# A change to a kernel

A Trainium2 kernel in raw Bass. Each change is traced through the code before it is run; then its result is given, and at the end why.

## The inputs

From the reference program:

~~~python
D_MODEL = 1024
BATCH = 1
SEQ = 512
DEPTH = 2
DEC_BATCH = 8
DEC_SEQ = 8
PAST_LEN = 2048
PAGE_SIZE = 128
N_A_LAYERS = DEPTH // 2
N_B_LAYERS = DEPTH - N_A_LAYERS
GROUP_SIZE = 16
N_GROUPS = D_MODEL // GROUP_SIZE
STATE_DIM = 64
HEAD_DIM = 64
N_Q_HEADS = D_MODEL // HEAD_DIM
N_KV_HEADS = max(1, N_Q_HEADS // 8)
Q_PER_KV = N_Q_HEADS // N_KV_HEADS
WINDOW = 128
WIN_BUF = min(WINDOW, PAST_LEN)
ATTN_SCALE = 1.0 / math.sqrt(HEAD_DIM)
PEER_HEADS = 8
N_KEYS = 128
N_EXPERTS = N_KEYS * N_KEYS
PEER_TOPK = 16
PEER_DKEY = 256
PEER_DHALF = PEER_DKEY // 2
PEER_BLOCK = 128
EPS = 1e-5
kernel_name = 'yoco_s5_swa_sink_peer_step'
~~~

The reference program's inputs, by name, type and shape:

~~~text
x_prompt: float32 [1, 512, 1024]
x_sample: float32 [8, 8, 1024]
state_ssm_re: float32 [1, 8, 64, 64]
state_ssm_im: float32 [1, 8, 64, 64]
cache_k_win: float32 [8, 128, 2, 64]
cache_v_win: float32 [8, 128, 2, 64]
norm_mix: float32 [2, 1024]
norm_ffn: float32 [2, 1024]
norm_kv: float32 [1024]
norm_final: float32 [1024]
ssm_lam_re: float32 [1, 64, 64]
ssm_lam_im: float32 [1, 64, 64]
ssm_log_dt: float32 [1, 64]
ssm_b_re: float32 [1, 64, 64, 16]
ssm_b_im: float32 [1, 64, 64, 16]
ssm_c_re: float32 [1, 64, 16, 64]
ssm_c_im: float32 [1, 64, 16, 64]
ssm_d: float32 [1, 1024]
ssm_w_glu: float32 [1, 1024, 2048]
w_kv: float32 [1024, 256]
w_q: float32 [1, 1024, 1024]
attn_sinks: float32 [1, 16]
w_o: float32 [1, 1024, 1024]
peer_w_q: float32 [2, 1024, 2048]
peer_sub_keys: float32 [2, 8, 2, 128, 128]
peer_u: float32 [2, 16384, 1024]
peer_v: float32 [2, 16384, 1024]
~~~

## The kernel

This version passes the check below. Parts that the changes do not touch are left out, as marked.

~~~python
from contextlib import ExitStack
import concourse.bass as bass
from concourse import mybir
ALU = mybir.AluOpType
ACT = mybir.ActivationFunctionType
AX = mybir.AxisListType
F32 = mybir.dt.float32
BF16 = mybir.dt.bfloat16
I32 = mybir.dt.int32
U32 = mybir.dt.uint32
P = 128
D = 1024
KT = D // P
SEQ, NSEQ, STEPS = 512, 8, 8
TOK = SEQ + NSEQ * STEPS
FULL = SEQ // P
TILES = FULL + 1
LAST = TOK - SEQ
Q = 8
CH = SEQ // Q
NC = CH + NSEQ
# ... lines 22 to 24 left out
HEADS, NKEY, TOPK = 8, 128, 16
QH, KVH, HD = 16, 2, 64
QPK = QH // KVH
WIDE = P + LAST
# ... lines 29 to 35 left out
        self.eng, self.sem, self.n = eng, sem, 0
# ... lines 37 to 45 left out
        self.eng, self.sem, self.n = eng, sem, 0
# ... lines 47 to 56 left out
PAIR_ORDER = (0, 1, 2, 3, 3, 0, 1, 2)
# ... lines 58 to 60 left out
        self.layer, self.group, self.pair, self.tile, self.i = layer, group, pair, tile, i
# ... lines 62 to 70 left out
    for layer in range(2):
# ... lines 72 to 77 left out
SLOT = all_slots()
# ... lines 79 to 89 left out
GLU_STEP = {at: n for n, at in enumerate(GLU_AT)}
# ... lines 91 to 103 left out
    return slice(0, P if q in (24, 25) else 2 * P + LAST * (q // 8 % 2))
# ... lines 105 to 108 left out
        self.tensor, self.scalar, self.vector, self.bank = {}, {}, {}, {}
        self.at = 0
# ... lines 111 to 121 left out
        self.bank[name] = len(self.bank) % 2, len(self.bank) // 2
        self.at = max(self.at, earliest)
# ... lines 124 to 133 left out
    for half in range(2):
# ... lines 135 to 137 left out
    at = TOPK * slot + 1
# ... lines 139 to 149 left out
    return start + len(steps), {i: plan.put(plan.scalar, total + 2 + n, (name + "scale", tile, i))
                                for n, i in enumerate(steps)}
def attend(plan, group):
# ... lines 153 to 155 left out
    if group == 0:
# ... lines 157 to 162 left out
        kt = plan.by_scalar(("kt", 0), 1, kv + 2)
# ... lines 164 to 166 left out
    else:
# ... lines 168 to 171 left out
        kt = plan.by_scalar(("kt", 2), 1, kv + 2)
# ... lines 173 to 195 left out
    for g in range(2):
# ... lines 197 to 199 left out
        if group and g == 0:
# ... lines 201 to 206 left out
            _, scores = softmax_steps(plan, "s", FULL, range(4), peak + 2, free + 2)
# ... lines 208 to 214 left out
        for half in range(2):
# ... lines 216 to 241 left out
def build(nc, io):
    with ExitStack() as ctx:
        def sb(name, shape, dt=F32):
            return ctx.enter_context(nc.sbuf_tensor(name, shape, dt))
        def sem(name):
            return ctx.enter_context(nc.semaphore(name))
# ... lines 248 to 279 left out
        H = area(38400, TILES, D)
# ... lines 281 to 291 left out
        XNA = area(35328, 2, D)
        GAIN = area(37376, D)
        WQ = area(43520, KT, 4 * P)
        KEYS = area(47616, 2, 4, NKEY)
        XTA = area(48640, KT, 2 * P)
        QTS = area(50688, 2, 2, 2 * P + LAST)
        SC = area(51968, 2, NKEY)
        KVN = area(7680, 2 * P)
        MASK = area(7936, 2 * P)
        W = area(13824, KT, D)
        PROBS = W.rearrange("p (t a h) (i n) -> p t a h i n", t=2, a=KVH, h=2, n=P)
        WKV = area(22016, KT, 2 * P)
# ... lines 304 to 308 left out
        GCOL = area(28352, 2, KT)
# ... lines 310 to 330 left out
        rt = sb("rt", [P, TILES, 4])
        ident = sb("ident", [P, P])
# ... lines 333 to 355 left out
        ps = ctx.enter_context(nc.psum_tensor("ps", [P, 8, 512], F32))
# ... lines 357 to 365 left out
        ends_copied, glu_late_in, c_paired = sem("ends_copied"), sem("glu_late_in"), sem("c_paired")
        k_copied, k_kept, pair_cleared = sem("k_copied"), sem("k_kept"), sem("pair_cleared")
        within_ready, within_copied, y_added = sem("within_ready"), sem("within_copied"), sem("y_added")
        turned, turned_out = sem("turned"), sem("turned_out")
        skip_scaled, states_placed = sem("skip_scaled"), sem("states_placed")
        skip_made, k_in, k_ready = sem("skip_made"), [sem(f"k_in{half}") for half in range(2)], sem("k_ready")
        v_ready, v_act = sem("v_ready"), sem("v_act")
        scanned, y_ready, y_out = sem("scanned"), sem("y_ready"), sem("y_out")
# ... lines 374 to 379 stand in the diff
        wqa_in, wkv_in, buf_in, win_out = sem("wqa_in"), sem("wkv_in"), sem("buf_in"), sem("win_out")
        wo_in, mask_in, smask_in, gcol_in = sem("wo_in"), sem("mask_in"), sem("smask_in"), sem("gcol_in")
        y_ready2, y_stored = sem("y_ready2"), sem("y_stored")
        last_ms, last_root = sem("last_ms"), sem("last_root")
        ms_ready, root_ready, x_ready = sem("ms_ready"), sem("root_ready"), sem("x_ready")
        xt_ready, xt_copied, x_cur = sem("xt_ready"), sem("xt_copied"), sem("x_cur")
        turned_q, turned_q_copied = sem("turned_q"), sem("turned_q_copied")
        sc_ready, sc_copied, halved = sem("sc_ready"), sem("sc_copied"), sem("halved")
# ... lines 388 to 413 left out
        def turned_x(tile):
            return XTA if tile < 2 else XTB
# ... lines 416 to 423 left out
        def x_of(n):
            tile = n % TILES
            if tile < 2:
                return tile, XNA[:, tile, :], XTA[:, :, tile * P:(tile + 1) * P]
            at = (tile - 2) * P
            return tile, XNB[:, tile - 2, :], XTB[:, :, at:at + (LAST if tile == FULL else P)]
        def x_rows(tile):
            return XNA[:, tile, :] if tile < 2 else XNB[:, tile - 2, :]
        def columns(tile):
            at = tile % 2 * P if tile < FULL else 2 * P
            return slice(at, at + (P if tile < FULL else LAST))
# ... lines 435 to 439 left out
        def v_copy(copy, r, pairs, ri, g2):
# ... lines 441 to 446 left out
            return copy(dst, src)
        def z_copy(copy, r):
            kt, half = r // 2, r % 2
            steps = slice(4 * half, 4 * half + 4)
            src = ps[:, r % 2, 0:4 * NC].rearrange("p (s c) -> p s c", c=NC)
            copy(ZT[:, kt, 0:SEQ].rearrange("p (a i s) -> p s i a", i=Q, s=Q)[:, steps],
# ... lines 453 to 464 left out
        def _(sp):
# ... lines 466 to 472 left out
            sp.dma_start(ident[:, :], io["ident"]).then_inc(ident_in, 16)
# ... lines 474 to 494 left out
            sp.wait_ge(z_ready, 2 * KT)
            sp.dma_start(WGLU[:, 0:4, :], glu[:, 4:8, :]).then_inc(glu_late_in, 16)
            sp.dma_start(H[:, 0:FULL, :], io["x"][0:SEQ, :].rearrange("(t p) d -> p t d", p=P)).then_inc(h_in, 16)
            sp.dma_start(H[0:LAST, FULL, :], io["x"][SEQ:TOK, :]).then_inc(h_in, 16)
            sp.dma_start(iota[:, :], io["iota"]).then_inc(iota_in, 16)
            sp.dma_start(GAIN, io["gains"][2:3, :].partition_broadcast(P)).then_inc(router_gain_in, 16)
            sp.dma_start(sinks[:, :], io["sinks"]).then_inc(sinks_in, 16)
            def load_pair(n):
                layer, m = n // 8, PAIR_ORDER[n % 8]
# ... lines 504 to 508 left out
                if n % 8 != 4:
                    sp.dma_start(WQ, wq[:, :, 4 * P * m:4 * P * (m + 1)]).then_inc(wq_in, 16)
                sp.dma_start(KEYS[:, n % 2, :, :], io["keys"][layer][:, 4 * m:4 * m + 4, :]).then_inc(wq_in, 16)
# ... lines 512 to 517 left out
            sp.wait_ge(mixed, 8)
            sp.dma_start(H[LAST:P, FULL, :], H[0:LAST, FULL, :]).then_inc(twice, 16)
# ... lines 520 to 526 left out
            sp.wait_ge(x_ready, TILES)
            sp.dma_start(GAIN, io["gains"][3:4, :].partition_broadcast(P)).then_inc(router_gain_in, 16)
# ... lines 529 to 556 left out
            sp.dma_start(H[LAST:P, FULL, :], H[0:LAST, FULL, :]).then_inc(twice, 16)
            sp.dma_start(GAINF, io["gains"][5:6, :].partition_broadcast(P)).then_inc(gainf_in, 16)
            load_pair(13)
            def store(t):
                n = P if t < FULL else LAST
                sp.wait_ge(y_ready2, FINALS.index(t) + 1)
                sp.dma_start(io["y"][t * P:t * P + n, :], H[0:n, t, :]).then_inc(y_stored, 16)
# ... lines 564 to 573 left out
        def _(dve):
            c = Chain(dve, s_dve)
            def mul(out, a, b):
                return dve.tensor_tensor(out, a, b, ALU.mult)
# ... lines 578 to 616 left out
            dve.tensor_scalar(w[:, 4, :], w[:, 4, :], -1.0, PI / 2, ALU.mult, ALU.add).then_inc(angles, 1)
            c(mul(w[:, 8, :], lr, dt))
            exact_exp(mag, w[:, 8, :])
            def spread_of_x(step):
# ... lines 621 to 625 left out
                else:
# ... lines 627 to 631 left out
                    mul(r, r, t).then_inc(spread, 1)
# ... lines 633 to 661 left out
            dve.engine_nop().then_inc(bb_ready, 1)
            n = Q - 1
            tE = TMP[:, 0:PAIRS * n * GS].rearrange("p (q s j) -> p q s j", s=n, j=GS)
            for ri in range(2):
# ... lines 666 to 670 left out
                dve.tensor_tensor(out, out, tE, ALU.add if ri else ALU.subtract).then_inc(e_ready, 1)
# ... lines 672 to 676 left out
            for ri in range(2):
                out = CA[:, ri, :, 1:Q + 1, :]
                c(mul(out, powers(pw, 0, Q + 1)[:, :, 1:Q + 1], over(CRAW[:, ri], Q)))
                c(mul(tC, powers(pw, 1, Q + 1)[:, :, 1:Q + 1], over(CRAW[:, 1 - ri], Q)))
# ... lines 681 to 684 left out
                dve.engine_nop().then_inc(ca_ready, 1)
# ... lines 686 to 694 left out
            def carry(out, now, v_in, power):
# ... lines 696 to 699 left out
                for i in range(2):
                    ins = mul(products[:, i], factor[:, i], now)
                c(ins)
                c(dve.tensor_tensor(out, v_in, products[:, 0], ALU.add))
                dve.tensor_tensor(out[:, 0], out[:, 0], products[:, 1, 1], ALU.subtract)
                c(dve.tensor_tensor(out[:, 1], out[:, 1], products[:, 1, 0], ALU.add))
# ... lines 706 to 717 left out
            dve.engine_nop().then_inc(scanned, 1)
            carry(hs.rearrange("p r b q -> p r q b"), h0.rearrange("p r b q -> p r q b"), V[:, :, :, CH:NC], 1)
            dve.engine_nop().then_inc(state_ready, 2)
            def z_copies(kt):
                dve.wait_ge(z_ready, 2 * kt + 2)
                z_copy(dve.tensor_copy, 2 * kt + 1).then_inc(z_dve, 1)
            dve.wait_ge(within_copied, 2 * PR)
            for r in range(PR):
                dve.wait_ge(y_ready, r + 1)
                for g2 in range(2):
                    kept = within(r)[:, g2]
                    dve.tensor_tensor(kept, y_bank(r, g2), kept, ALU.add).then_inc(y_added, 1)
                if r:
                    z_copies(r - 1)
            z_copies(KT - 1)
            def mean_square(n):
                t, x, _ = x_of(n)
                c(dve.scalar_tensor_tensor(x, H[:, t, :], 1.0, H[:, t, :], ALU.mult, ALU.mult,
                                           accum_out=rt[:, t, 0:1]))
                dve.tensor_scalar(rt[:, t, 0:1], rt[:, t, 0:1], 1.0 / D, EPS, ALU.mult, ALU.add).then_inc(ms_ready, 1)
            def refine(n):
                t, _, _ = x_of(n)
                dve.wait_ge(root_ready, n + 1)
                rsqrt_refined(rt[:, t, 2:3], rt[:, t, 1:2], rt[:, t, 0:1], rt[:, t, 3:4])
# ... lines 742 to 750 stand in the diff
            def mix_half(n):
# ... lines 752 to 758 stand in the diff
            route = Steps(dve, s_route)
            cand, cand2 = (x.rearrange("p a b -> p (a b)") for x in (CAND, CAND2))
            def halves(j, step):
                for i in range(2):
                    sc, sc2, v, at = SC[:, i, :], SC2[:, i, :], top[:, i, :], topi[:, i, :]
                    if step == 0:
                        if i == 0:
                            dve.wait_ge(sc_copied, j + 1)
# ... lines 767 to 783 left out
            def merge(j, step):
                if step == 0:
                    dve.wait_ge(halved, j + 1)
                    route(dve.tensor_tensor(CAND, top[:, 0, :].unsqueeze(2).to_broadcast([P, TOPK, TOPK]),
                                            top[:, 1, :].unsqueeze(1).to_broadcast([P, TOPK, TOPK]), ALU.add))
# ... lines 789 to 801 left out
            def name_experts(j, step):
# ... lines 803 to 810 left out
                elif step == 2:
                    route(mul(EQ, EQ, topi[:, :, :].unsqueeze(2).to_broadcast(full)))
                elif step == 3:
                    route(dve.tensor_reduce(picked[:, :, :], EQ, AX.X, ALU.add))
                else:
                    if j > 3:
                        dve.wait_ge(products, PE_DONE[j - 3])
                    dve.scalar_tensor_tensor(eid[:, j % 4, :], picked[:, 0, :], float(NKEY), picked[:, 1, :],
                                             ALU.mult, ALU.add).then_inc(eid_ready, 1)
# ... lines 820 to 822 left out
            def dot(j, k):
# ... lines 824 to 828 left out
                else:
                    x = x_rows(SLOT[j].tile)
                dve.tensor_tensor_reduce(UROWS[:, g % RING, :], UROWS[:, g % RING, :], x, 1.0, 0.0,
                                         ALU.mult, ALU.add, hp[:, j % 2, k:k + 1]).then_inc(dots, 1)
# ... lines 833 to 839 left out
            def add_row(j, k):
# ... lines 841 to 848 left out
                dve.scalar_tensor_tensor(H[:, t, :], VROWS[:, g % RING, :], av[:, j % 2, k:k + 1], H[:, t, :],
                                         ALU.mult, ALU.add).then_inc(rows_added, 1)
# ... lines 851 to 856 left out
            def final_square(t, n):
                dve.wait_ge(flushed, BLOCKS[max(j for j in range(SLOTS) if SLOT[j].tile == t) + 1])
                c(dve.scalar_tensor_tensor(YSQ[0:n, :], H[0:n, t, :], 1.0, H[0:n, t, :], ALU.mult, ALU.mult,
                                           accum_out=rt[0:n, t, 0:1]))
                dve.tensor_scalar(rt[0:n, t, 0:1], rt[0:n, t, 0:1], 1.0 / D, EPS, ALU.mult, ALU.add).then_inc(last_ms, 1)
# ... lines 862 to 866 left out
            def attention_mean(t):
                dve.wait_ge(a_squares, t + 1)
                dve.tensor_scalar(rt[:, t, 0:1], rt[:, t, 0:1], 1.0 / D, EPS, ALU.mult, ALU.add).then_inc(a_means, 1)
            def attention_refine(t):
# ... lines 871 to 876 left out
                mul(r, r, w).then_inc(a_refined, 1)
            def mask_scores(t, i):
# ... lines 879 to 883 left out
                dve.scalar_tensor_tensor(PROBS[:, t % 2, :, h[0]:2, i, :],
                                         ps[:, bank_of(task), 0:n].rearrange("p (a h n) -> p a h n", a=2, n=P), SCALE,
                                         MASK.rearrange("p (h n) -> p h n", n=P)[:, h[0]:2, :].unsqueeze(1)
                                         .to_broadcast([P, KVH, len(h), P]), ALU.mult, ALU.add).then_inc(emptied_by(task), 1)
# ... lines 888 to 899 left out
            def add_output(t, b):
# ... lines 901 to 903 left out
                dve.tensor_tensor(rows, rows, ps[0:tokens(t), bank_of(task), :], ALU.add).then_inc(emptied_by(task), 1)
            def sample_mask(r):
# ... lines 906 to 908 left out
                dve.scalar_tensor_tensor(SB[:, 2 * r:2 * r + 2, :],
                                         ps[:, bank_of(task), 0:2 * WIDE].rearrange("p (a b) -> p a b", a=2), SCALE,
                                         SMASK[:, 2 * r:2 * r + 2, :], ALU.mult, ALU.add).then_inc(emptied_by(task), 1)
# ... lines 912 to 947 left out
            def between(j, k):
# ... lines 949 to 963 left out
                if j > 0 and k in SLOT[j - 1].dve_rows:
# ... lines 965 to 969 left out
                if j in NORM_IN:
                    n = NORM_IN[j]
                    if k == 2:
                        if n % TILES == FULL:
                            dve.wait_ge(twice, 16 * (n // TILES + 1))
                        if n < TILES:
                            dve.wait_ge(mixed, 2 * n)
# ... lines 977 to 993 left out
            def first_slot(k):
                if k == 7:
                    mix_whole(1)
# ... lines 997 to 1014 left out
            def slots():
# ... lines 1016 to 1020 left out
                for k in SLOT[-1].dve_rows:
                    add_row(SLOTS - 1, k)
                flush(SLOTS - 1)
            def route_first(j):
                for step in range(5):
                    halves(j, step)
                for step in range(5):
                    merge(j, step)
                for step in range(5):
                    name_experts(j, step)
                invert(j)
                for step in range(5):
# ... lines 1033 to 1040 stand in the diff
            normalise(0)
            route_first(0)
            dve.wait_ge(sinks_in, 16)
            slots()
            final_square(3, P)
            final_scale(3, P)
        @block.scalar
        def _(act):
# ... lines 1049 to 1059 left out
            for s in range(Q):
                act.activation(XN[0:NC, :, Q - 1 - s, :], X[0:NC, s, :].rearrange("p (g j) -> p g j", j=GS), ACT.Copy,
                               scale=st[0:NC, 3, s:s + 1]).then_inc(normed, 1)
            act.wait_ge(bb_ready, 1)
            for ri in range(2):
                act.copy(E[:, ri, :, 0:GS], Bb[:, ri]).then_inc(ends_copied, 1)
            def turned_copy(r, out, src):
                act.wait_ge(turned, r + 1)
                act.copy(out, src).then_inc(turned_out, 1)
# ... lines 1069 to 1072 left out
            act.copy(CA[:, 0, :, 0, :], CRAW[:, 0]).then_inc(ends_copied, 1)
            act.activation(CA[:, 1, :, 0, :], CRAW[:, 1], ACT.Copy, scale=-1.0).then_inc(ends_copied, 1)
# ... lines 1075 to 1078 left out
            for ri in range(2):
                for g2 in range(2):
                    rows = slice(SD * g2, SD * g2 + SD)
                    act.activation(CPAIR[rows, ri, :, GS * g2:GS * g2 + GS], CRAW[rows, ri], ACT.Copy,
                                   scale=-1.0 if ri else 1.0).then_inc(c_paired, 1)
            for r, pairs in enumerate(VR):
                act.wait_ge(v_ready, r + 1)
                for ri in range(2):
                    for g2 in range(2):
                        v_copy(act.copy, r, pairs, ri, g2).then_inc(v_act, 1)
            act.wait_ge(ident_in, 16)
            act.wait_ge(skip_scaled, 1)
            for j in range(GS):
                last = act.activation(SKIP[:, :, j], dsk, ACT.Copy, scale=ident[0:GS, j:j + 1])
# ... lines 1093 to 1095 left out
            act.copy(HP[:, :, :, CH:NC], h0.rearrange("p r b q -> p r q b")).then_inc(states_placed, 1)
            for half in range(2):
                act.wait_ge(k_ready, half + 1)
                act.copy(K[:, Q - 1, half * PAIRS:(half + 1) * PAIRS, :],
                         ps[:, 4 + half, :].rearrange("p (g j) -> p g j", j=GS)).then_inc(k_copied, 1)
            for r in range(PR):
                act.wait_ge(within_ready, r + 1)
                for g2 in range(2):
                    act.copy(within(r)[:, g2], y_bank(r, g2)).then_inc(within_copied, 1)
            def z_copies(kt):
                act.wait_ge(z_ready, 2 * kt + 1)
                z_copy(act.copy, 2 * kt).then_inc(z_act, 1)
# ... lines 1108 to 1114 left out
            z_copies(KT - 1)
            def sigmoid(out, source, after, count):
                act.wait_ge(gate_mm, count)
                if after:
                    act.wait_ge(mixed, after)
                act.activation(out, source, ACT.Sigmoid).then_inc(gated, 1)
            def sigmoid_whole(t):
                sigmoid(XNA[:, t, :], ps[:, 3:5, :].rearrange("p a b -> p (a b)") if t else
                        ps[:, 6:8, :].rearrange("p a b -> p (a b)"), 0, t + 1)
            def sigmoid_half(n):
                rows = slice(0, P if 2 + n // 2 < FULL else LAST)
                sigmoid(SG[rows, :], ps[rows, 6, :], n + 2, n + 3)
            def root(n):
                t, _, _ = x_of(n)
                act.wait_ge(ms_ready, n + 1)
                act.activation(rt[:, t, 1:2], rt[:, t, 0:1], ACT.Sqrt).then_inc(root_ready, 1)
            def xt_copy(n):
                _, _, xt = x_of(n)
# ... lines 1133 to 1143 stand in the diff
                if j > 1:
                    act.wait_ge(dots, TOPK * j)
                else:
                    act.wait_ge(gated, 2)
                act.copy(ps[:, 3:5, :].rearrange("p a b -> p (a b)"), x_rows(s.tile)).then_inc(x_cur, 1)
            def sc_copy(j):
# ... lines 1150 to 1156 stand in the diff
                soft(act.activation(lowest[:, j % 2:j % 2 + 1], best_v[:, 0:1], ACT.Copy, scale=-1.0))
                soft.settle()
                if j > 1:
                    act.wait_ge(weights, j - 1)
                act.activation(exps[:, j % 2, :], best_v[:, :], ACT.Exp, bias=lowest[:, j % 2:j % 2 + 1],
                               accum_out=sums[:, j % 2, 0:1]).then_inc(exps_done, 1)
            def gelu(j):
                act.wait_ge(dots, TOPK * (j + 1))
                act.activation(ge[:, j % 2, :], hp[:, j % 2, :], ACT.Gelu).then_inc(gelus, 1)
            def diagonal(j, k):
                s = SLOT[j]
# ... lines 1168 to 1175 left out
                act.activation(DIAG[:, g % 4, :], (fold if s.packed else ident)[:, :], ACT.Copy,
                               scale=av[:, j % 2, k:k + 1]).then_inc(diags, 1)
            def late_copies(tile):
# ... lines 1179 to 1181 left out
                source = ps[:, 5, 0:4 * n].rearrange("p (q h n) -> p q h n", q=2, h=2)
                act.copy(QTS[:, 0, :, columns(tile)], source[:, 0])
                act.copy(QTS[:, 1, :, columns(tile)], source[:, 1]).then_inc(turned_q_copied, 1)
            def copy_turned(name, n, half):
# ... lines 1186 to 1188 left out
                act.copy(turned_x(tile)[:, 4 * half:4 * half + 4, columns(tile)],
                         ps[:, bank_of(task), :].rearrange("p (k n) -> p k n", n=P)[:, :, 0:tokens(tile)])\
                   .then_inc(emptied_by(task), 1)
            def copy_keys_values(t):
# ... lines 1193 to 1195 left out
                if t:
                    await_filled(act, ("kt", t - 1))
                if t == FULL:
                    act.wait_ge(win_out, 48)
                act.copy(KVN[0:n, :], ps[0:n, bank_of(task), 0:2 * P])
                act.copy(VT[0:n, t, :], ps[0:n, bank_of(task), P:2 * P]).then_inc(emptied_by(task), 1)
            def copy_keys(t):
                task = "kt", t
                await_filled(act, task)
                if t == FULL:
                    act.copy(KNT, ps[:, bank_of(task), 0:LAST]).then_inc(emptied_by(task), 1)
                    return
                act.wait_ge(padded, 1)
                for a in range(KVH):
                    rows = slice(a * HD, a * HD + HD)
                    last = act.copy(KZ[rows, a, t * P:(t + 1) * P], ps[rows, bank_of(task), 0:P])
                last.then_inc(emptied_by(task), 1)
            def copy_queries(group, i):
# ... lines 1214 to 1216 left out
                act.copy(QT[:, i, 0:n], ps[:, bank_of(task), 0:n]).then_inc(emptied_by(task), 1)
            def copy_probs(t, i):
# ... lines 1219 to 1222 left out
                act.copy(PROBS[:, t % 2, :, h[0]:2, i, :],
                         ps[:, bank_of(task), 0:n].rearrange("p (a h n) -> p a h n", a=2, n=P)).then_inc(emptied_by(task), 1)
            def copy_weighed(t, r):
                task = "pv", t, r
                await_filled(act, task)
                for a in range(KVH):
                    rows = slice(a * HD, a * HD + HD)
# ... lines 1230 to 1260 left out
            def square(t):
                act.wait_ge(flushed, BLOCKS[max(j for j in range(PER_LAYER) if SLOT[j].tile == t) + 1])
                act.activation(x_rows(t), H[:, t, :], ACT.Square, accum_out=rt[:, t, 0:1]).then_inc(a_squares, 1)
            def attention_root(t):
                act.wait_ge(a_means, t + 1)
                act.activation(rt[:, t, 1:2], rt[:, t, 0:1], ACT.Sqrt).then_inc(a_roots, 1)
            def shrink(t):
                act.wait_ge(a_refined, t + 1)
                act.activation(x_rows(t), H[:, t, :], ACT.Copy, scale=rt[:, t, 2:3]).then_inc(a_x, 1)
            def scale_kv_weights(k):
                act.wait_ge(wkv_in, 16)
                act.wait_ge(gcol_in, 32)
                act.activation(WKV[:, k, :], WKV[:, k, :], ACT.Copy, scale=GCOL[:, 0, k:k + 1]).then_inc(wkv_scaled, 1)
            def scale_query_weights(group, k):
                act.wait_ge(wqa_in, 16 * (group + 1))
                act.wait_ge(gcol_in, 32)
                act.activation(W[:, k, :], W[:, k, :], ACT.Copy, scale=GCOL[:, 1, k:k + 1]).then_inc(wqa_scaled, 1)
# ... lines 1278 to 1305 left out
            def scale_sample_probs(r):
                act.wait_ge(s_inverses, 1)
                for b in (2 * r, 2 * r + 1):
                    act.activation(SB[:, b, :], SB[:, b, :], ACT.Copy, scale=mx[:, 2, 2, b:b + 1]).then_inc(s_probs, 1)
            def attend(name, *at):
# ... lines 1311 to 1342 left out
                elif name == "scale":
# ... lines 1344 to 1348 left out
            def beside(j, k):
                if k == (11 if j == 1 else 9) and j in TURNED_IN:
                    q = TURNED_IN[j]
                    turned_copy_of(q, 0, query_columns(q), turned_before(q, 1))
                if k == 2 and j in COPIED_IN:
                    q = COPIED_IN[j]
                    turned_copy_of(q, 1, query_columns(q), turned_before(q, 2))
# ... lines 1356 to 1369 left out
                if k == 10 and j == 0:
                    root(1)
                    xt_copy(1)
                    for half in range(2):
                        turned_copy_of(0, half, columns(1), half + 5)
                if k == 0 and j == 1:
                    for half in range(2):
                        turned_copy_of(1, half, columns(1), half + 7)
                for step in PLAN.scalar.get((j, k), ()):
                    attend(*step)
            def final_root(t, n):
                act.wait_ge(last_ms, FINALS.index(t) + 1)
                act.activation(rt[0:n, t, 1:2], rt[0:n, t, 0:1], ACT.Sqrt).then_inc(last_root, 1)
            def slots():
                for j in range(SLOTS):
                    if j > 1 and SLOT[j].first:
                        to_psum(j)
                    if j:
                        gelu(j - 1)
                    for k in range(TOPK):
                        if j:
                            diagonal(j - 1, k)
                        beside(j, k)
                gelu(SLOTS - 1)
# ... lines 1394 to 1405 stand in the diff
            to_psum(1)
            act.wait_ge(fold_in, 16)
            slots()
            final_root(3, P)
        @block.tensor
        def _(pe):
            pe.wait_ge(ident_in, 16)
            pe.wait_ge(normed, Q)
            for r, groups in enumerate(UR):
                if r >= 4:
                    pe.wait_ge(turned_out, r - 3)
                for i, g in enumerate(groups):
                    mm = pe.transpose(ps[:, r % 4, i * NC:(i + 1) * NC], XN[0:NC, g, :, :].rearrange("p s j -> p (s j)"), ident[0:NC, 0:NC])
                mm.then_inc(turned, 1)
            pe.wait_ge(ends_copied, 2)
            for r, (ri, q0) in enumerate(WR):
# ... lines 1422 to 1424 left out
                for i in range(4):
                    mm = pe.transpose(ps[:, n % 4, i * P:(i + 1) * P], E[:, ri, q0 + i, :], ident[:, :])
# ... lines 1427 to 1441 left out
            for b in range(2):
# ... lines 1443 to 1449 left out
                pe.matmul(ps[:, 4 + b, :], ident[0:GS, :], SKIP[:, 32 * b:32 * b + 32, :].rearrange("p g j -> p (g j)"),
# ... lines 1451 to 1457 left out
            def turn_z(kt):
                pe.wait_ge(y_out, 2 * kt + 2)
                for r in (2 * kt, 2 * kt + 1):
                    if r > 1:
                        pe.wait_ge(z_dve if r % 2 else z_act, r // 2)
                    for i in range(4):
                        mm = pe.transpose(ps[:, r % 2, i * NC:(i + 1) * NC],
                                          Z[0:NC, 4 * (r % 2) + i, kt * P:(kt + 1) * P], ident[0:NC, 0:NC])
# ... lines 1466 to 1480 left out
            for r in range(PR):
# ... lines 1482 to 1485 left out
                for i in range(8):
                    q, g2 = 4 * r + i // 2, i % 2
                    rows = slice(SD * g2, SD * g2 + SD)
# ... lines 1489 to 1496 left out
            turn_z(KT - 1)
            pe.wait_ge(z_act, KT)
            pe.wait_ge(z_dve, KT)
            pe.wait_ge(glu_in, 16)
            def gate_part(t, bank, b, at, kt):
                n = P if t < FULL else LAST
                return pe.matmul(ps[0:n, bank, :], ZT[:, kt, t * P:t * P + n],
                                 WGLU[:, (kt + 4) % KT, at + 512 * b:at + 512 * (b + 1)], start=(kt == 0), stop=(kt == KT - 1))
            def gate_bank(t, bank, b, at):
                for kt in range(KT):
                    mm = gate_part(t, bank, b, at, kt)
                return mm
            def xt(n, parts):
                _, x, _ = x_of(n)
                if 0 in parts:
                    pe.wait_ge(x_ready, n + 1)
                    if n:
                        pe.wait_ge(xt_copied, n)
                for k in parts:
# ... lines 1516 to 1529 stand in the diff
                if k == 0:
                    await_both(pe, "xt", TILES + tile)
                    pe.wait_ge(turned_q_copied, 56 if tile == 3 else 57)
                n = tokens(tile)
                at = columns(tile)
                for m in (2 * k, 2 * k + 1):
                    part, kt = divmod(m, KT)
                    mm = pe.matmul(ps[:, 5, part * n:(part + 1) * n], WQ[:, kt, part * P:(part + 1) * P],
                                   XTB[:, kt, at], start=(kt == 0), stop=(kt == KT - 1))
                if k == TOPK - 1:
                    mm.then_inc(turned_q, 1)
            def scores(j):
                s = SLOT[j]
                pe.wait_ge(turned_q_copied, turned_by(j))
                if j:
                    pe.wait_ge(sc_copied, j)
                at = columns(s.tile)
                for n, q in enumerate(s.heads):
                    rows = slice(n * LAST, n * LAST + LAST) if s.packed else slice(0, P)
                    for i in range(2):
                        mm = pe.matmul(ps[rows, 2, i * P:(i + 1) * P], QTS[:, q % 2, i, at],
                                       KEYS[:, q // 2 % 2, q % 2 * 2 + i, :], start=True, stop=True)
                mm.then_inc(sc_ready, 1)
            def add_product(j, k):
                s = SLOT[j]
# ... lines 1555 to 1574 left out
            def turn(name, n, half, piece):
                task = (name, n, half)
                bank = begin(task, piece)
                if piece == 0:
                    if name == "ax":
                        pe.wait_ge(a_x, n + 1)
                    else:
                        pe.wait_ge(x_ready, n + 1)
                        pe.wait_ge(mixed, 8)
                for i in (2 * piece, 2 * piece + 1):
                    k = 4 * half + i
                    mm = pe.transpose(ps[:, bank, i * P:(i + 1) * P], x_rows(n % TILES)[:, k * P:(k + 1) * P], ident[:, :])
                end(mm, task, piece == 1)
            def keys_values(t, piece):
                task = "kv", t
                bank = begin(task, piece)
                if piece == 0:
                    await_both(pe, "ax", t)
                    pe.wait_ge(wkv_scaled, KT)
                for k in (2 * piece, 2 * piece + 1):
                    mm = pe.matmul(ps[0:tokens(t), bank, 0:2 * P], turned_x(t)[:, k, columns(t)], WKV[:, k, :],
                                   start=(k == 0), stop=(k == KT - 1))
                end(mm, task, piece == 3)
            def turn_keys(t):
                task = "kt", t
                bank = begin(task, 0)
                await_emptied(pe, ("kv", t))
                end(pe.transpose(ps[:, bank, 0:P], KVN[:, 0:P], ident[:, :]), task, True)
            def attention_queries(group, i, piece):
                task = "q", group, i
                bank = begin(task, piece)
                if piece == 0:
                    await_both(pe, "ax", FULL if group else 1)
                    pe.wait_ge(wqa_scaled, KT * (group + 1))
# ... lines 1609 to 1613 left out
            def attention_scores(t, i):
# ... lines 1615 to 1617 left out
                await_emptied(pe, ("kt", t))
# ... lines 1619 to 1664 left out
            def sample_scores(r):
# ... lines 1666 to 1669 left out
                await_emptied(pe, ("kt", FULL))
# ... lines 1671 to 1695 left out
            def attend(name, *at):
                if name in ("xt", "ax"):
# ... lines 1698 to 1700 left out
                elif name == "kt":
# ... lines 1702 to 1720 left out
            def beside(j, k):
                if k == 0 and j == 1:
                    for half in range(2):
                        queries(1, half, columns(1), 6 + half, range(KT))
                    scores(2)
                places = FIRST_QUERY_AT if j == 1 else QUERY_AT
                if j in TURNED_IN and k in places:
                    q = TURNED_IN[j]
                    if k == places[0]:
                        if q < 8:
                            pe.wait_ge(xt_copied, 2)
                        else:
                            await_both(pe, "xt", {1: FULL, 2: TILES + 1, 3: TILES + (2 if q < 26 else FULL)}[q // 8])
                    half, first = divmod(2 * places.index(k), KT)
                    queries(q, half, query_columns(q), turned_before(q, half), range(first, first + 2))
                if j in LATE_IN:
                    late_queries(LATE_IN[j], k)
                if k == 4 and 0 < j < SLOTS - 2:
                    scores(j + 2)
                if (j, k) in GLU_STEP:
                    n, kt = divmod(GLU_STEP[j, k], KT)
                    n, value = divmod(n, 2)
                    if kt == 0:
                        pe.wait_ge(mixed if value else gated, n + 2)
                    mm = gate_part(2 + n // 2, 7 if value else 6, n % 2, 0 if value else D, kt)
                    if kt == KT - 1:
                        mm.then_inc(value_ready if value else gate_mm, 1)
# ... lines 1748 to 1755 left out
                for k in range(TOPK):
                    add_product(SLOTS - 1, k)
            banks = [(6 + b, b, D) for b in range(2)] + [(b, b, 0) for b in range(2)]
            for bank, b, at in banks:
                for kt in range(4):
                    gate_part(0, bank, b, at, kt)
            pe.wait_ge(glu_late_in, 16)
# ... lines 1763 to 1778 stand in the diff
                mm = gate_bank(1, b, b, 0)
            mm.then_inc(value_ready, 1)
            pe.wait_ge(gated, 2)
            xt(1, range(KT))
            pe.wait_ge(xt_copied, 2)
            for half in range(2):
                queries(0, half, columns(1), half + 4, range(KT))
            slots()
        @block.gpsimd
        def _(pool):
            pool.wait_ge(gain_in, 16)
            pool.wait_ge(b_in, 16)
            for g2 in range(2):
                rows = slice(SD * g2, SD * g2 + SD)
# ... lines 1793 to 1802 left out
            for half in range(2):
                pool.wait_ge(k_ready, half + 1)
                groups = slice(half * PAIRS, (half + 1) * PAIRS)
# ... lines 1806 to 1808 left out
            def gather_u(j, k):
# ... lines 1810 to 1814 left out
                pool.indirect_dma_start(UROWS[:, g % RING, :], None, io[f"peer_u{SLOT[j].layer}"],
                                        bass.IndirectOffsetOnAxis(ap=eid[:, j % 4, k:k + 1], axis=0))\
                    .then_inc(u_in[g % RING], 16)
            def gather_v(j, k):
                g = TOPK * j + k
                if g >= RING:
                    before, row = divmod(g - RING, TOPK)
                    if row in SLOT[before].rows:
                        pool.wait_ge(products, PE_DONE[before] + SLOT[before].rows.index(row) + 1)
                    else:
                        pool.wait_ge(rows_added, DVE_DONE[before] + SLOT[before].dve_rows.index(row) + 1)
                pool.indirect_dma_start(VROWS[:, g % RING, :], None, io[f"peer_v{SLOT[j].layer}"],
# ... lines 1827 to 1835 left out
def _laid_out(inp):
# ... lines 1837 to 1841 left out
    x = np.concatenate([f["x_prompt"].reshape(SEQ, D), f["x_sample"].reshape(TOK - SEQ, D)])
    lam = [f["ssm_lam_re"][0], f["ssm_lam_im"][0], np.broadcast_to(f["ssm_log_dt"][0][:, None], (G, SD))]
    row, col = np.arange(P)[:, None], np.arange(2 * P)[None, :]
    seen = (row + P - col >= 0) & (row + P - col < P)
    masks = np.concatenate([np.where(seen & (col >= P), 0.0, NEG), np.where(seen, 0.0, NEG)], 1).astype(np.float32)
    step, b, col = (row % STEPS)[:, :, None], np.arange(NSEQ)[None, :, None], np.arange(WIDE)[None, None, :]
    new = col - P
    seen = np.where(new < 0, step + P - col < P, (new // STEPS == b) & (new % STEPS <= step))
# ... lines 1850 to 1901 left out
~~~

## The check

Each version is built for the chip and then run in the instruction-level simulator with its race detector on. The run must end, and the outputs must be finite and agree with the reference within bounds. A version can fail by a data race, a semaphore race, a deadlock, NaN or inf, wrong values, a read of memory that it has not written, or a refusal by the build. The simulator fills memory that was never written with NaN and refuses most reads of bytes that still belong to an earlier tile.

## Change 1, to the kernel above

~~~diff
--- before.py
+++ after.py
@@ -374,6 +374,7 @@
         z_ready, z_act, z_dve = sem("z_ready"), sem("z_act"), sem("z_dve")
         glu_in, h_in, gate_mm = sem("glu_in"), sem("h_in"), sem("gate_mm")
         gated, value_ready, mixed = sem("gated"), sem("value_ready"), sem("mixed")
+        first_value, raw_ready, raw_turned = sem("first_value"), sem("raw_ready"), sem("raw_turned")
         states_out, state_ready = sem("states_out"), sem("state_ready")
         s_dve, s_act = sem("s_dve"), sem("s_act")
         wq_in, iota_in, sinks_in, gainf_in = sem("wq_in"), sem("iota_in"), sem("sinks_in"), sem("gainf_in")
@@ -742,9 +743,16 @@
             def normalise(n):
                 t, x, _ = x_of(n)
                 dve.scalar_tensor_tensor(x, H[:, t, :], rt[:, t, 2:3], GAIN, ALU.mult, ALU.mult).then_inc(x_ready, 1)
+            def mix_first(b):
+                at = slice(512 * b, 512 * b + 512)
+                dve.wait_ge(gated, 1)
+                dve.wait_ge(first_value, b + 1)
+                c(mul(XNA[:, 0, at], XNA[:, 0, at], ps[:, b, :]))
+                c(dve.tensor_tensor(H[:, 0, at], H[:, 0, at], XNA[:, 0, at], ALU.add))
+                mul(XNA[:, 1, at], H[:, 0, at], GAIN[:, at]).then_inc(raw_ready, 1)
             def mix_whole(t):
                 dve.wait_ge(gated, t + 1)
-                dve.wait_ge(value_ready, t + 1)
+                dve.wait_ge(value_ready, t)
                 c(mul(XNA[:, t, :], XNA[:, t, :], ps[:, 0:2, :].rearrange("p a b -> p (a b)")))
                 dve.tensor_tensor(H[:, t, :], H[:, t, :], XNA[:, t, :], ALU.add).then_inc(mixed, 1)
                 dve.wait_ge(mixed, t + 1)
@@ -752,7 +760,7 @@
                 t, at = 2 + n // 2, n % 2 * 512
                 rows = slice(0, P if t < FULL else LAST)
                 dve.wait_ge(gated, n + 3)
-                dve.wait_ge(value_ready, n + 3)
+                dve.wait_ge(value_ready, n + 2)
                 c(mul(SG[rows, :], SG[rows, :], ps[rows, 7, :]))
                 dve.tensor_tensor(H[rows, t, at:at + 512], H[rows, t, at:at + 512], SG[rows, :], ALU.add).then_inc(mixed, 1)
                 dve.wait_ge(mixed, n + 3)
@@ -1033,8 +1041,10 @@
                     halves(j + 1, step)
             dve.wait_ge(y_ready, PR)
             dve.wait_ge(h_in, 32)
-            mix_whole(0)
             dve.wait_ge(router_gain_in, 16)
+            for b in range(2):
+                mix_first(b)
+            dve.engine_nop().then_inc(mixed, 1)
             dve.wait_ge(iota_in, 16)
             mean_square(0)
             refine(0)
@@ -1133,11 +1143,15 @@
                 act.wait_ge(xt_ready, n + 1)
                 source = ps[:, 6:8, :].rearrange("p a (k n) -> p (a k) n", n=P)[:, :, 0:xt.shape[2]]
                 act.copy(xt, source).then_inc(xt_copied, 1)
-            def turned_copy_of(q, half, at, count):
+            def raw_copy(b):
+                act.wait_ge(raw_turned, b + 1)
+                source = ps[:, 6 + b, :].rearrange("p (k n) -> p k n", n=P)
+                return act.copy(XTA[:, 4 * b:4 * b + 4, 0:P], source)
+            def turned_copy_of(q, half, at, count, bank=5):
                 act.wait_ge(turned_q, count)
                 if half == 0 and q > 1:
                     act.wait_ge(sc_ready, LAST_USE[q - 2] + 1)
-                act.copy(QTS[:, q % 2, half, at], ps[:, 5, at]).then_inc(turned_q_copied, 1)
+                act.copy(QTS[:, q % 2, half, at], ps[:, bank, at]).then_inc(turned_q_copied, 1)
             def to_psum(j):
                 s = SLOT[j]
                 act.wait_ge(x_ready, TILES * s.layer + s.tile + 1)
@@ -1150,7 +1164,12 @@
                 act.wait_ge(sc_ready, j + 1)
                 if j > 0:
                     act.wait_ge(halved, j)
-                act.copy(SC.rearrange("p a n -> p (a n)"), ps[:, 2, 0:2 * P]).then_inc(sc_copied, 1)
+                if SLOT[j].layer == 0 and SLOT[j].tile == 0:
+                    act.wait_ge(x_ready, 1)
+                    act.activation(SC.rearrange("p a n -> p (a n)"), ps[:, 2, 0:2 * P], ACT.Copy,
+                                   scale=rt[:, 0, 2:3]).then_inc(sc_copied, 1)
+                else:
+                    act.copy(SC.rearrange("p a n -> p (a n)"), ps[:, 2, 0:2 * P]).then_inc(sc_copied, 1)
             soft = Steps(act, s_soft)
             def softmax(j):
                 act.wait_ge(ranked, j + 1)
@@ -1394,12 +1413,13 @@
                 for k in range(TOPK):
                     diagonal(SLOTS - 1, k)
             sigmoid_whole(0)
+            raw_copy(0)
+            raw_copy(1).then_inc(xt_copied, 1)
             root(0)
-            xt_copy(0)
             act.wait_ge(states_out, 32)
             for q in range(2):
                 for half in range(2):
-                    turned_copy_of(q, half, columns(0), 2 * q + half + 1)
+                    turned_copy_of(q, half, columns(0), 2 * q + half + 1, 4 if (q, half) == (0, 1) else 5)
                 sc_copy(q)
             softmax(0)
             sigmoid_whole(1)
@@ -1516,14 +1536,20 @@
                     mm = pe.transpose(ps[:, 6 + k // 4, (k % 4) * P:(k % 4 + 1) * P], x[:, k * P:(k + 1) * P], ident[:, :])
                 if KT - 1 in parts:
                     mm.then_inc(xt_ready, 1)
-            def queries(q, half, at, copied, parts):
+            def raw_turn(b):
+                pe.wait_ge(raw_ready, b + 1)
+                for k in range(4):
+                    mm = pe.transpose(ps[:, 6 + b, k * P:(k + 1) * P],
+                                      XNA[:, 1, (4 * b + k) * P:(4 * b + k + 1) * P], ident[:, :])
+                mm.then_inc(raw_turned, 1)
+            def queries(q, half, at, copied, parts, bank=5):
                 x = (XTB if q // 8 % 2 else XTA)[:, :, at]
                 if 0 in parts:
                     pe.wait_ge(wq_in, wq_by(q // 2))
                     pe.wait_ge(turned_q_copied, copied)
                 col = q % 2 * 2 * P + half * P
                 for k in parts:
-                    mm = pe.matmul(ps[:, 5, at], WQ[:, k, col:col + P], x[:, k, :], start=(k == 0), stop=(k == KT - 1))
+                    mm = pe.matmul(ps[:, bank, at], WQ[:, k, col:col + P], x[:, k, :], start=(k == 0), stop=(k == KT - 1))
                 if KT - 1 in parts:
                     mm.then_inc(turned_q, 1)
             def late_queries(tile, k):
@@ -1763,16 +1789,25 @@
             for bank, b, at in banks:
                 for kt in range(4, KT):
                     mm = gate_part(0, bank, b, at, kt)
-                if b:
-                    mm.then_inc(value_ready if at == 0 else gate_mm, 1)
-            gate_bank(1, 3, 0, D)
+                if at == 0:
+                    mm.then_inc(first_value, 1)
+                elif b:
+                    mm.then_inc(gate_mm, 1)
             pe.wait_ge(gated, 1)
-            xt(0, range(KT))
+            raw_turn(0)
+            for kt in range(2):
+                gate_part(1, 3, 0, D, kt)
+            raw_turn(1)
+            gate_part(1, 3, 0, D, 2)
             pe.wait_ge(xt_copied, 1)
-            for q in range(2):
-                for half in range(2):
-                    queries(q, half, columns(0), 2 * q + half, range(KT))
-                scores(q)
+            queries(0, 0, columns(0), 0, range(KT))
+            queries(0, 1, columns(0), 0, range(KT), 4)
+            scores(0)
+            for half in range(2):
+                queries(1, half, columns(0), 2 + half, range(KT))
+            scores(1)
+            for kt in range(3, KT):
+                gate_part(1, 3, 0, D, kt)
             gate_bank(1, 4, 1, D).then_inc(gate_mm, 1)
             pe.wait_ge(mixed, 1)
             for b in range(2):
~~~

### Trace

1. Hunks in order.
 - Semaphores `first_value`, `raw_ready`, `raw_turned` are added.
 - Vector: `mix_first(b)` reads PSUM bank b, updates `XNA[:, 0]` and `H[:, 0]`, writes the gained raw rows to `XNA[:, 1]` and raises `raw_ready`. `mix_whole` waits `value_ready` at t, `mix_half` at n + 2.
 - Vector start: `mix_whole(0)` becomes two `mix_first` calls and a nop raising `mixed`, after `router_gain_in`.
 - Scalar: `raw_copy(b)` copies bank 6 + b to `XTA[:, 4b:4b+4, 0:P]`. `turned_copy_of` gains a bank. `sc_copy` scales layer 0, tile 0 by `rt[:, 0, 2:3]` after `x_ready` 1.
 - Scalar start: `xt_copy(0)` goes. Two raw copies come before `root(0)`, the second raising `xt_copied`. Query (0, 1) is read from bank 4.
 - Tensor: `raw_turn(b)` transposes `XNA[:, 1]` into bank 6 + b and raises `raw_turned`. `queries` gains a bank.
 - Tensor start: `first_value` replaces tile 0's `value_ready`. `xt(0, range(KT))` goes. Tile 1's bank 3 gate is cut into kt 0-1, 2 and 3-7. Query (0, 1) goes to bank 4.

2. Does `first_value` count right? `banks` is (6,0,D), (7,1,D), (0,0,0), (1,1,0). The second trip gives `gate_mm` 1, the third `first_value` 1, the fourth `first_value` 2. `mix_first(0)` may read bank 0 while PE writes bank 1, which are distinct banks. `mix_first(1)` waits for 2, after bank 1's last matmul. Both wait for `gated` 1, so the sigmoid in `XNA[:, 0]` is written.

3. Is a same-engine read stale in `mix_first`? The product and the H addition are each wrapped in `c(...)`, and the gain product reads H only after that. Each half uses its own 512 columns. GAIN is loaded, because `dve.wait_ge(router_gain_in, 16)` now stands first. The nop then sets `mixed` to 1. Both reads of banks 0 and 1 were settled through `c` before it, so `pe.wait_ge(mixed, 1)` protects tile 1's value banks.

4. `XNA[:, 1]` has a new early writer. The next writer is `sigmoid_whole(1)` on ACT, which comes after `raw_copy(1)` waited for `raw_turned` 2. The transposes that read both halves are complete by then, and they themselves waited for `raw_ready` 2. The area is floats 36352 to 37376. What overlapping area lived there earlier is in omitted lines and is not guessed at.

5. Do the raw transposes collide in PSUM? `pe.wait_ge(gated, 1)` means that the sigmoid's read of banks 6 and 7 has ended. `raw_turn(0)` writes bank 6, then kt 0 and 1 go to bank 3, then `raw_turn(1)` writes bank 7 while ACT may read bank 6. The banks differ. The bank 3 group keeps its bits: its one `start` is kt 0, and nothing else printed in this stretch writes bank 3. The Trainium skill, on PSUM, puts the clearing at the written bank's quadrants only.

6. Bank 4 for query (0, 1): PE writes it without awaiting a copy (`copied` 0). Its earlier readers are behind `pe.wait_ge(y_out, 2 * kt + 2)` at 16, as far as the printed lines show. ACT copies it at `turned_q` 2 and raises `turned_q_copied` to 2. `queries(1, 0, ..., copied 2)` waits for that value, so `gate_bank(1, 4, 1, D)`, later on PE, overwrites bank 4 after the copy. This order holds.

7. Is the deferred scale right? Scores are linear in x, and tile 0's token is the partition of `ps[rows, 2, ...]`, so the per-partition scale `rt[:, 0, 2:3]` is the missing factor. `x_ready` 1 comes from `normalise(0)`, which follows `refine(0)`. ACT runs `root(0)` before `sc_copy(0)`, so DVE's wait for `root_ready` 1 is met and there is no cycle here. `scores(1)` needs `sc_copied` 1 and `turned_q_copied` 4, and both arrive.

8. `value_ready` after the shift: tile 1 makes it 1, and `mix_whole(1)` waits for t = 1. The first value half makes it 2, and `mix_half(0)` waits for 2. The last, n = 5, waits for 7, reached by 1 + 6. `mixed` still totals 1 + 1 + 6 = 8, as `sp.wait_ge(mixed, 8)` needs.

9. The removed blocks had increments of their own. `xt_copy(0)` raised `xt_copied` to 1, and `raw_copy(1).then_inc(xt_copied, 1)` replaces that. `xt(0, range(KT))` raised `xt_ready`: `if KT - 1 in parts: mm.then_inc(xt_ready, 1)`. What replaces it? `raw_turn` ends with `mm.then_inc(raw_turned, 1)`, which is a different semaphore. Nothing in the diff adds to `xt_ready`.

10. Who waits on `xt_ready`? `xt_copy(n)` keeps the context line `act.wait_ge(xt_ready, n + 1)`. Its first remaining call is in ACT's `beside` at j = 0, k = 10: `root(1)` then `xt_copy(1)`. That waits for `xt_ready` 2. Before the change the counts were xt(0) giving 1 and xt(1) giving 2.

11. Run PE now. After tile 1's gates, `gated` reaches 2 and `xt(1, range(KT))` runs. Its wait for `xt_copied` 1 is met by `raw_copy(1)`. Its wait for `x_ready` 2 is met by the vector work for tile 1, whose `root(1)` precedes `xt_copy(1)` on ACT. The transposes finish and `xt_ready` becomes 1. The next PE line is `pe.wait_ge(xt_copied, 2)`.

12. `xt_copied` stands at 1 from `raw_copy(1)`. The second increment is the copy inside `xt_copy(1)`, which ACT has not issued because it waits for `xt_ready` 2. PE cannot issue anything more, since it waits for `xt_copied` 2. ACT waits on PE and PE waits on ACT.

13. Could another call supply the missing count? The only printed increment of `xt_ready` is in `xt`. Later transposes of tiles use `turn`, which ends through `end(mm, task, ...)`. Any further `xt` call inside `slots()` or `beside` sits behind PE's blocked wait. The stretch from the gates to `slots()` is printed in full, with one `xt` call in it. Omitted lines could not unblock this short of an unrelated increment elsewhere.

14. Is anything met before the block? Steps 2 to 8 found no open race among the printed lines up to slot 0. `to_psum(1)` writes banks 3 and 4 only after `gated` 2, when `sigmoid_whole(1)` has read them, and PE's bank 4 query is long copied. A blind spot is the omitted overlay of `XNA[:, 1]`.

15. Forecast: the count of `xt_ready` is one short on every schedule. ACT should stop at `xt_copy(1)` and PE at `pe.wait_ge(xt_copied, 2)`. The other engines should then run out of work, and the run should not end. This certain hang ranks above the merely unseen overlay.

Verdict before the run: it deadlocks (chance of passing: 3 in 100).

### Result

The version deadlocked.

~~~text
DeadlockException: Deadlock detected!
simulate(): machine quiescent with 14 timeline(s) still parked — deadlock:
  Core 0: ACT is stuck at I-8906 (TensorCopy, kernel.py:1145): xt_ready (Sem188) is 1 and must be >= 2. Everything found on this core that adds to it has run; PE I-13339 (Matmult, kernel.py:1536) is the last in program order.
  Core 0: PL is stuck at I-19780 (RegisterMove, just before kernel.py:1861): products (Sem206) is 0 and must be >= 1. PE I-13364 (Matmult, kernel.py:1589) would add 1, but comes 20 ins
~~~

## Trying a fix

Steps 9 to 12 found it: ACT I-8906 at line 1145 needs `xt_ready` 2, but PE I-13339, its last adder, leaves 1. PL's cut `products` line only follows. Since `xt_copy(0)` went too, `xt_copy` should wait for n; the transposes need no second increment.

~~~diff
--- before.py
+++ after.py
@@ -1141,5 +1141,5 @@
             def xt_copy(n):
                 _, _, xt = x_of(n)
-                act.wait_ge(xt_ready, n + 1)
+                act.wait_ge(xt_ready, n)
                 source = ps[:, 6:8, :].rearrange("p a (k n) -> p (a k) n", n=P)[:, :, 0:xt.shape[2]]
                 act.copy(xt, source).then_inc(xt_copied, 1)
~~~

`xt(1)` raises `xt_ready` to 1 after its last transpose, which is now exactly what `xt_copy(1)` awaits. Its copy raises `xt_copied` to 2 and frees PE. The increment still covers both banks, so no early read opens. A left-out reader of `xt_ready`, or a race or wrong value beyond slot 0 that the stop hid, remains possible. The tile 0 scale and the shifted `value_ready` counts agree in the printed lines, so passing is likely. Chance of passing: 84 in 100.

The patched version passed the check.

The run confirms that `xt_copy(1)` now gets its count and that nothing behind the old stop fails the check; the patched version was not run on a chip. The patch cures the fault: the copy still waits for the last transpose of `xt(1)`. It gives up no overlap and no part of the change. Another place is PE's `raw_turn`, where one extra `xt_ready` increment after bank 7 would keep `n + 1`; that was not run.

## Why change 1 failed

The rule, from the code, is that a wait's threshold must not exceed the total that the semaphore can still reach. Before the change `xt(0)` and `xt(1)` gave 1 and 2, which matched `n + 1`. A chip would hang too: the Trainium skill on debugging hangs names an unsatisfiable set of semaphore waits as a usual cause. The chip was not run.

The trace in hindsight. The forecast before the first run was right, and for the real cause. Steps 9 to 12 decided it, and they hold. The message settles step 13's doubt about left-out lines, since everything found that adds to `xt_ready` had run. Steps 4 and 14 left the earlier use of the `XNA[:, 1]` area open, and step 6 relied on printed lines only for bank 4's earlier readers. The patched version keeps both accesses and was not refused for them, which settles nothing about a chip.

To carry over. When a change removes an increment of a semaphore or moves it to another, recount the old semaphore for every remaining wait on it. A threshold built from the trip number, here `n + 1` in `xt_copy`, is easily missed.
